# A change to a kernel

A Trainium2 kernel in raw Bass. Each change is traced through the code before it is run; then its result is given, and at the end why.

## The inputs

From the reference program:

~~~python
D_MODEL = 1024
BATCH = 1
SEQ = 1024
DEPTH = 1
DEC_BATCH = 1
DEC_SEQ = 256
PAST_LEN = 128
GRID_W = 64
BLOCK = 128
WINDOW = 128
ROPE_THETA = 10000.0
EPS = 1e-6
NEG_INF = -1e30
A_HEADS = 16
A_KV = 4
A_HD = 64
A_Q = A_HEADS * A_HD
A_KVW = A_KV * A_HD
B_HEADS = 8
B_KV = 2
B_HD = 128
B_Q = B_HEADS * B_HD
B_KVW = B_KV * B_HD
IN_COLS = A_Q + 2 * A_KVW + B_Q + 2 * B_KVW
IN_SPLITS = (A_Q, A_Q + A_KVW, A_Q + 2 * A_KVW, A_Q + 2 * A_KVW + B_Q, A_Q + 2 * A_KVW + B_Q + B_KVW)
N_BRANCH = 2
PK_HEADS = 8
N_KEYS = 128
N_EXPERTS = N_KEYS * N_KEYS
PK_DIM = 256
PK_HALF = PK_DIM // 2
PK_TOPK = 16
PEER_CHUNK = 128
kernel_name = 'hybrid_window_axial_peer_encoder'
_drawn_inputs = setup_inputs
def setup_inputs(seed: int = 0) -> dict:
    key = jax.random.key(seed)
    ks = jax.random.split(key, 20)
    f32 = jnp.float32
    D = D_MODEL
    def nrm(k, shape, scale):
        return jax.random.normal(k, shape, f32) * scale
    return {
        'x_prompt': nrm(ks[0], (BATCH, SEQ, D), 1.0),
        'x_sample': nrm(ks[1], (DEC_BATCH, DEC_SEQ, D), 1.0),
        'g_mix': 1.0 + nrm(ks[2], (DEPTH, D), 0.02),
        'w_in': nrm(ks[3], (DEPTH, D, IN_COLS), D ** -0.5),
        'w_gate': nrm(ks[4], (DEPTH, D, N_BRANCH * D), D ** -0.5),
        'b_gate': nrm(ks[5], (DEPTH, N_BRANCH * D), 0.02),
        'sink': nrm(ks[6], (DEPTH, A_HEADS), 0.5),
        'q_norm_g': 1.0 + nrm(ks[7], (DEPTH, B_HD), 0.02),
        'k_norm_g': 1.0 + nrm(ks[8], (DEPTH, B_HD), 0.02),
        'w_oa': nrm(ks[9], (DEPTH, A_Q, D), A_Q ** -0.5),
        'w_ob': nrm(ks[10], (DEPTH, B_Q, D), B_Q ** -0.5),
        'w_out': nrm(ks[11], (DEPTH, D, D), D ** -0.5),
        'g_ffn': 1.0 + nrm(ks[12], (DEPTH, D), 0.02),
        'w_query': nrm(ks[13], (DEPTH, D, PK_HEADS * PK_DIM), D ** -0.5),
        'sub_keys': nrm(ks[14], (DEPTH, PK_HEADS, 2, N_KEYS, PK_HALF), PK_HALF ** -0.5),
        'expert_u': nrm(ks[15], (DEPTH, N_EXPERTS, D), D ** -0.5),
        'expert_v': nrm(ks[16], (DEPTH, N_EXPERTS, D), PK_HEADS ** -0.5),
        'g_final': 1.0 + nrm(ks[17], (D,), 0.02),
    }
def setup_inputs(seed=0):
    import zlib
    import numpy as np
    out = dict(_drawn_inputs(seed))
    spreads = {}
    factors = {'g_mix': 4.646,
     'b_gate': 8.0,
     'sink': 8.0,
     'q_norm_g': 8.0,
     'k_norm_g': 8.0,
     'g_final': 8.251,
     'g_ffn': 8.0}
    for name, (base, spread) in spreads.items():
        noise = np.random.default_rng([zlib.crc32(name.encode()), seed]).standard_normal(out[name].shape)
        drawn = base * np.exp(spread * noise) if base else spread * noise
        out[name] = __import__('jax').numpy.asarray(drawn.astype(out[name].dtype))
    for name, factor in factors.items():
        out[name] = (out[name] * factor).astype(out[name].dtype)
    return out
~~~

## The kernel

This version passes the check below. Parts that the changes do not touch are left out, as marked.

~~~python
import concourse.bass as bass
from concourse import mybir
from contextlib import ExitStack
F32 = mybir.dt.float32
F32R = mybir.dt.float32r
BF16 = mybir.dt.bfloat16
I32 = mybir.dt.int32
U32 = mybir.dt.uint32
ALU = mybir.AluOpType
ACT = mybir.ActivationFunctionType
AXX = mybir.AxisListType.X
P = 128
D = 1024
KD = D // P
# ... lines 15 to 29 left out
HEADS, KEYS, TOPK = 8, 128, 16
SLOTS = HEADS * TOPK
Q = 32
class Chain:
    def __init__(self, eng, sem):
        self.eng, self.sem = eng, sem
# ... lines 36 to 43 left out
    def leave(self, trips):
        assert self.n == self.per, (self.n, self.per)
# ... lines 46 to 59 left out
    def sem(self, name):
        handle = self.nc.alloc_semaphore(name=f"{self.tag}_{name}")
        self.sems.append(handle)
        return handle
# ... lines 64 to 69 left out
CHUNKS = COLS // CW
ORDER = (2, 3, 4, 5, 0, 1, 6, 7, 8, 9)
CHUNKS_AHEAD = 3
class Hidden:
    def __init__(self, nc, m, kept, tile, experts, g_final, x2, out, ring):
# ... lines 75 to 85 left out
        self.dotted, self.gelued, self.weighted, self.added = (m.sem(n) for n in ("dotted", "gelued", "weighted", "added"))
# ... lines 87 to 100 left out
    def gather_upto(self, pool, slots):
        while self.gathered < slots:
# ... lines 103 to 122 left out
    def add_of(self, dve, s, group):
        nc = self.nc
        if s % group == 0:
            c = slice(s, s + group)
            dve.wait_ge(self.gelued, s + group)
# ... lines 128 to 149 left out
    def gelu(self, act, s, group):
        c = slice(s, s + group)
        act.wait_ge(self.dotted, s + group)
        self.nc.scalar.activation(self.ge[:, c], self.dot[:, c], ACT.Gelu).then_inc(self.gelued, group)
# ... lines 154 to 158 left out
class Plan:
# ... lines 160 to 175 left out
    def added_by(self, place):
        done = list(self.order())[:(place + 1) * self.total // self.places]
        return self.first + sum(stage == "add" for stage, s in done)
# ... lines 179 to 184 left out
    def act(self, bg, act, place):
        for s in self.gelus(place):
            bg.gelu(act, s, self.group)
    def pool(self, bg, pool, place):
        bg.gather_upto(pool, min(SLOTS, self.added_by(place) + bg.RING))
def phase_norm(nc, sems, tag, nt, x, g_mix, ident_d, ident, eps, const_ld, eps_set, hT, load_weights):
    with ExitStack() as ctx:
# ... lines 192 to 201 left out
        with nc.Block() as block:
# ... lines 203 to 252 left out
            def _(pe):
                pe.wait_ge(const_ld, 32)
                for t in range(nt):
# ... lines 256 to 258 left out
                    for k in range(KD):
                        last = nc.tensor.transpose(tp[:, t % 2, k * P:(k + 1) * P], ht[:, t % 2, k * P:(k + 1) * P], ident[:])
                    last.then_inc(h_transposed, 1)
def phase_project(nc, sems, tag, nt, x, g_mix, w_all, ident_d, proj, rope, k_norm_g, state_d, given=None, bg=None):
    with ExitStack() as ctx:
        m = Mem(nc, ctx, sems, tag)
        NL, RB, SIDES = (CHUNKS_AHEAD, 1, 1) if bg else (6, 2, 2)
        hT, w = given or (m.sb("hT", [P, KD, nt * P]), m.sb("w", [P, NL, KD, CW]))
# ... lines 267 to 300 left out
        UNITS = CHUNKS * nt
        plan = Plan(0, SLOTS, UNITS, 1, 1)
        STEP = 5 if nt > 4 else 3
        KEY_LAG = 5 if nt > 4 else 3
        def key_tile(u, stage_of_key):
            t, off = divmod(u - (4 * nt + 1) - stage_of_key, STEP)
            return t if off == 0 and 0 <= t < nt else None
        with nc.Block() as block:
            @block.sync
            def _(sp):
# ... lines 311 to 318 left out
                for u in range(UNITS):
                    c, t = divmod(u, nt)
# ... lines 321 to 343 left out
                if bg:
                    sp.wait_ge(mm_tile, nt * (CHUNKS - 1))
                    bg.load_last(sp, w[:, (CHUNKS - 2) % NL, :, :].rearrange("p (a k) c -> p a (k c)", k=KD // 4))
                    bg.store(sp)
                for s in range(SG):
                    sp.wait_ge(stored[s], 16 * len(range(s, UNITS, SG)))
# ... lines 350 to 359 left out
            def _(act):
                for u in range(UNITS):
                    c, t = divmod(u, nt)
# ... lines 363 to 388 left out
            def _(dve):
# ... lines 390 to 393 left out
                for u in range(UNITS):
                    c, t = divmod(u, nt)
# ... lines 396 to 434 left out
            def _(pe):
                for u in range(UNITS):
                    c, t = divmod(u, nt)
# ... lines 438 to 442 left out
                    for k in range(KD):
                        last = nc.tensor.matmul(acc[:, u % 4, :], hT[:, k, t * P:(t + 1) * P], w[:, c % NL, k, :],
                                                start=(k == 0), stop=(k == KD - 1))
# ... lines 446 to 473 left out
class Early:
    def __init__(self, nc, m, w):
        self.w0, self.ld, self.src = m.sb("w0", [P, KD, 512]), m.sem("ld"), w
    def load(self, sp):
        sp.dma_start(self.w0[:], self.src.rearrange("(k p) c -> p k c", p=P)[:, :, 0:512]).then_inc(self.ld, 16)
class Fills:
    def __init__(self, G, banks, hiding):
        self.number, self.engine, self.count = {}, [], []
        done = [0, 0]
        def add(name, side):
            self.number[name] = len(self.engine)
            done[side] += 1
            self.engine.append(side)
            self.count.append(done[side])
# ... lines 488 to 499 left out
        self.total = done
# ... lines 501 to 513 left out
    def done(self, *name):
        return self.count[self.number[name]]
def phase_attend(nc, tag, nt, proj, rope, masks, sink, q_norm_g, ident_d, state_d, mixed, bg=None, slots=0, early=None):
    sems = []
    with ExitStack() as ctx:
# ... lines 519 to 559 left out
        def target(name):
            kind, i = name[0], name[1]
            if kind == "q":
                return qT[:, i % 2, 4 * name[2]:4 * name[2] + 4, :]
            if kind == "a":
                return pT_a[:, name[2] % 2, :]
            if kind == "b":
                return pT_b[:, 512 * name[3]:512 * name[3] + min(512, KEYS_B - 512 * name[3])]
            return OT[:, 512 * name[2]:512 * name[2] + 512]
        def empty(eng, copy, mine, name):
            if fills.side(*name) != mine:
                return
            kind, i = name[0], name[1]
            eng.wait_ge(t_full, fills.at(*name) + 1)
            if kind == "q" and i >= 2:
                eng.wait_ge(sa_full, BH * (i - 1))
                eng.wait_ge(sb_full, BH * (i - 1))
            if kind == "a" and BH * i + name[2] // 2:
                eng.wait_ge(values_a, BH * i + name[2] // 2)
            if kind == "b" and BH * i + name[2]:
                eng.wait_ge(values_b, BH * i + name[2])
            if kind == "o" and i:
                eng.wait_ge(ot_stored, 16 * i)
            copy(target(name), source(name)).then_inc(t_free[mine], 1)
        with nc.Block() as block:
            @block.sync
            def _(sp):
# ... lines 587 to 608 left out
                for i in range(G):
# ... lines 610 to 616 left out
                    for name in (("o", i, 1), ("o", i, 3)):
                        sp.wait_ge(t_free[fills.side(*name)], fills.done(*name))
# ... lines 619 to 656 left out
            def _(act):
# ... lines 658 to 673 left out
                for i in range(G):
                    for g in range(BH):
# ... lines 676 to 688 left out
                        if bg and g in (1, 5):
                            bg.gelu(act, hidden(i, g - 1), 4)
# ... lines 691 to 773 left out
            def _(pe):
# ... lines 775 to 778 left out
                def moved(*name):
                    pe.wait_ge(t_free[fills.side(*name)], fills.done(*name))
# ... lines 781 to 848 left out
                for i in range(G):
                    for g in range(BH):
# ... lines 851 to 859 left out
                        for kind, j, c in fills.others(i, g, G):
                            (queries if kind == "q" else results)(j, c)
# ... lines 862 to 864 left out
def phase_merge(nc, tag, G, x, mixed, proj, b_gate, w_oa, w_ob, w_out, ident_d, x2, bg=None, first=0, early=None):
    sems = []
    with ExitStack() as ctx:
# ... lines 868 to 870 left out
        wa = (early.w0, m.sb("wa1", [P, KD, 512]))
        wb = tuple(m.sb(f"wb{h}", [P, KD, 512]) for h in range(2))
        wo = m.sb("wo", [P, KD, D])
# ... lines 874 to 897 left out
        with nc.Block() as block:
# ... lines 899 to 1013 left out
            def _(pe):
                def branch(i, h):
                    if h == 0:
                        pe.wait_ge(mix_ld[i % 2], 16 * (i // 2 + 1))
                    for br, w in enumerate((wa, wb)):
# ... lines 1019 to 1022 left out
                        for k in range(KD):
                            last = nc.tensor.matmul(Y[:, br, h * 512:h * 512 + 512],
                                                    mixT[:, i % 2, (br * KD + k) * P:(br * KD + k + 1) * P],
                                                    w[h][:, k, :], start=(k == 0), stop=(k == KD - 1))
                        last.then_inc(y_full, 1)
                def transpose(i):
# ... lines 1029 to 1033 left out
                    for k in range(KD):
                        last = nc.tensor.transpose(tb[:, k * P:(k + 1) * P], merged[:, k * P:(k + 1) * P], ident[:])
                    last.then_inc(m_transposed, 1)
                def project(i):
# ... lines 1038 to 1042 left out
                    for h in range(2):
                        for k in range(KD):
                            last = nc.tensor.matmul(Z[:, h * 512:h * 512 + 512], mT[:, k * P:(k + 1) * P],
                                                    wo[:, k, h * 512:h * 512 + 512], start=(k == 0), stop=(k == KD - 1))
# ... lines 1047 to 1049 left out
def phase_query(nc, tag, x2, g_ffn, w_query, sub_keys, ident_d, iota_d, kept, x_next, g_mix, first_ds, hT_next, w_first):
    sems = []
    with ExitStack() as ctx:
        m = Mem(nc, ctx, sems, tag)
        B = ST
        assert B == 2 and PT_ == HEADS
        ident, iota, gffn, gmix = m.sb("ident", [P, P]), m.sb("iota", [P, TOPK]), m.sb("gffn", [P, D]), m.sb("gmix", [P, D])
        wq, keys = m.sb("wq", [P, 2, KD, 512]), m.sb("keys", [P, 2 * HEADS, KEYS])
        eps = m.sb("eps", [P, 1])
        xn, h_, hT = m.sb("xn", [P, B, D]), m.sb("h", [P, B, D]), m.sb("hT", [P, KD, B * P])
# ... lines 1060 to 1064 left out
        rest = m.sb("rest", [P, B, 2, KEYS])
# ... lines 1066 to 1071 left out
        qp, sc = m.ps("qp", [P, 2, 2, B, P]), m.ps("sc", [P, 2, B, 2, KEYS])
# ... lines 1073 to 1083 left out
        with nc.Block() as block:
# ... lines 1085 to 1172 left out
            def _(dve):
                link = Chain(dve, chain)
                each = range(B)
                def top16(lists):
                    def top8(eight, scores):
                        for vals, index, *rows in lists:
                            last = nc.vector.max(vals[:, eight], rows[scores])
                        link(last)
                        for vals, index, *rows in lists:
                            last = nc.vector.max_index(index[:, eight], vals[:, eight], rows[scores])
                        return last
                    top8(slice(0, 8), 0)
                    for vals, index, scores, left in lists:
# ... lines 1186 to 1190 left out
                def choose(h):
# ... lines 1192 to 1215 left out
                    link(nc.vector.scalar_tensor_tensor(idx[:, :, h * TOPK:(h + 1) * TOPK], sel[:, :, 0, :], float(KEYS),
# ... lines 1217 to 1242 left out
            def _(pe):
                def query(h):
# ... lines 1245 to 1248 left out
                    for p in range(2):
                        c = (2 * (h % 2) + p) * P
                        for k in range(KD):
                            last = nc.tensor.matmul(qp[:, h % 2, p, :, :].rearrange("p b c -> p (b c)"), wq[:, h // 2 % 2, k, c:c + P],
                                                    hT[:, k, :], start=(k == 0), stop=(k == KD - 1))
# ... lines 1254 to 1262 left out
                def transpose_t(t):
# ... lines 1264 to 1266 left out
                    for k in range(KD):
# ... lines 1268 to 1270 left out
                for i in range(B):
                    pe.wait_ge(h_ready, i + 1)
                    for k in range(KD):
# ... lines 1274 to 1286 left out
GATHERED, DENSE = (0, 1, 2, 3, 4), (5, 6, 7)
NORM_ORDER = (0, 5, 6, 7, 1, 2, 3, 4)
TURNED = len(DENSE) * P
JB = 4
EXPERT_CHUNKS = KEYS // JB
PAIR = 2
STEPS = SLOTS // PAIR
BLOCK = 4
LEAD = 5
# ... lines 1296 to 1301 stand in the diff
    def advance(self, k, whole=True):
        for _ in range(k):
            if self.e == len(GATHERED) * (STEPS + 1):
                return
            n, g = divmod(self.e, STEPS + 1)
            self.e += 1
            self.on("step", n, g)
            if g == STEPS:
                self.on("close", n)
                continue
            octet, off = 8 * n + g // 8, g % 8
            heads = {5: (8, 9), 6: (10, 11), 7: (12,)}.get(octet, (octet + LEAD,) if octet > 7 else ())
            for turn, head in enumerate(heads):
                if head >= HEADS * len(GATHERED):
                    continue
                tile, h = divmod(head, HEADS)
                four = slice(h - 3, h + 1)
                if whole and off == 1 + 2 * turn:
                    self.pick(tile, h)
                if not whole and off in (1, 3):
                    self.on("choose", tile, h, off // 2)
                if h % 4 == 3 and off == 5:
                    self.on("decode", tile, four)
                if h % 4 == 3 and off == 6:
                    self.on("soften", tile, four)
                if h % 4 == 3 and off == 7:
                    self.on("gates", tile, four)
    def pick(self, tile, h):
        for part in range(2):
            self.on("choose", tile, h, part)
    def pick_dense(self, tile, h):
        self.pick(tile, h)
        if h % 4 == 3:
            self.on("decode", tile, slice(h - 3, h + 1))
    def walk(self):
        on, first, every = self.on, DENSE[0], slice(0, HEADS)
        ends = {0: 0, 1: 1, 3: 2, 5: 4, 7: 6}
        for v in range(38):
            if v < 32:
                on("query", v)
            if 1 <= v <= 32:
                on("spread_q", v - 1)
            if v == 1:
                on("late")
            if v % 2 == 0 and 2 <= v <= 32:
                on("scores", (v - 2) // 2)
            if v % 2 and 3 <= v <= 33:
                on("spread_s", (v - 3) // 2)
            h, at = divmod(v - 5, 4)
            if 0 <= h < HEADS and at == 0:
                self.pick(GATHERED[0], h)
                if h in ends:
                    on("decode", GATHERED[0], slice(ends[h], h + 1))
                    on("soften", GATHERED[0], slice(ends[h], h + 1))
            if 0 <= h < HEADS and at == 1 and h in ends:
                on("gates", GATHERED[0], slice(ends[h], h + 1))
# ... lines 1358 to 1361 left out
            if v >= 12:
                self.advance(1 + v % 2)
        done = 0
        def blocks(k):
            nonlocal done
            for _ in range(k):
                on("block", done)
                if done:
                    on("spread_b", done - 1)
                done += 1
        def turned(d):
            on("soften", first + d, every)
            self.advance(1)
# ... lines 1375 to 1399 stand in the diff
                on("gelu", last[1])
            elif last:
# ... lines 1402 to 1410 stand in the diff
                spent += cost[kind]
                self.advance(before + round(rest * min(1.0, spent / whole)) - self.e, False)
            if c == 0 or c == EXPERT_CHUNKS:
                settle()
                last = None
            if c < EXPERT_CHUNKS:
                on("mult", c)
# ... lines 1418 to 1424 stand in the diff
        BACK = RING // PAIR
        NQ = P // Q
        NG, ND = len(GATHERED), len(DENSE)
        ident, iota = m.sb("ident", [P, P]), m.sb("iota", [P, P])
        gfin, keys, eps = m.sb("gfin", [P, D]), m.sb("keys", [P, 2 * HEADS, KEYS]), m.sb("eps", [P, 1])
        ring, h2, xr = m.sb("ring", [P, RING, 2 * D]), m.sb("h2", [P, 2, D]), m.sb("xr", [P, D])
        junk = m.sb("junk", [P, 2, D], mybir.dt.bfloat16)
        ysq, yo = m.sb("ysq", [P, 2, D]), m.sb("yo", [P, D])
        hT0, area = m.sb("hT0", [P, KD, 512]), m.sb("area", [P, 16384])
        top, topi = m.sb("top", [P, 2, TOPK]), m.sb("topi", [P, 3, 2, 4, TOPK], U32)
        topb, table = m.sb("topb", [P, 2, 4, TOPK], BF16), m.sb("table", [P, 2, TOPK], BF16)
        rest = m.sb("rest", [P, 2, KEYS])
# ... lines 1437 to 1443 left out
        diag = m.sb("diag", [P, 2, PAIR, Q])
        scl = m.sb("scl", [P, SCL, 2 * KEYS])
        ij_sb, gd_sb, ijgT = m.sb("ij", [P, 2, SLOTS]), m.sb("gd", [P, SLOTS]), m.sb("ijgT", [P, 2, 3, P])
        fold, unfold = m.sb("fold", [P, Q]), m.sb("unfold", [P, 2, Q])
        stat, fin, last3 = m.sb("stat", [P, 3, NT]), m.sb("fin", [P, 3]), m.sb("last3", [P, 3, ND])
        wq = area[:, 0:8192].rearrange("p (b k c) -> p b k c", b=2, k=KD)
        hT1 = area[:, 8192:12288].rearrange("p (k c) -> p k c", k=KD)
# ... lines 1451 to 1455 left out
        built = area[:, 0:8192].rearrange("p (b c j t) -> p b c j t", b=2, c=EXPERT_CHUNKS, j=JB)
# ... lines 1457 to 1459 left out
        oacc = area[:, 0:3072].rearrange("p (t c) -> p t c", t=ND)
        gc = area[:, 3072:6144].rearrange("p (b k j t) -> p b k j t", b=2, k=TURNED // Q, j=JB)
        vt = area[:, 6144:10240].rearrange("p (h j c) -> p h j c", h=2, j=JB)
        ut = area[:, 10240:13312].rearrange("p (b k c) -> p b k c", b=3, k=KD)
        act_e = area[:, 13312:16384].rearrange("p (b j t) -> p b j t", b=2, j=JB)
# ... lines 1465 to 1468 left out
        dx = area[:, 10240:13312].rearrange("p (t c) -> p t c", t=ND)
        dsq = area[:, 13312:16384].rearrange("p (t c) -> p t c", t=ND)
        dy = area[:, 6144:9216].rearrange("p (t c) -> p t c", t=ND)
        acc, wk = m.ps("acc", [P, NQ, 512]), m.ps("wk", [P, 4, 512])
# ... lines 1473 to 1479 left out
        s_stored, built_stored = ([m.sem(f"{n}{b}") for b in range(2)] for n in ("s_stored", "built_stored"))
        scl_free, best_ready, exp_ready = (m.sem(n) for n in ("scl_free", "best_ready", "exp_ready"))
        heads_chosen = [m.sem(f"heads_chosen{n}") for n in range(NG)]
        ij_ready, ij_turned, ij_spread = (m.sem(n) for n in ("ij_ready", "ij_turned", "ij_spread"))
        a_ready, b_ready, gp_full, gp_spread = (m.sem(n) for n in ("a_ready", "b_ready", "gp_full", "gp_spread"))
        h_ld, row_ld = [m.sem(f"h_ld{b}") for b in range(2)], [m.sem(f"row_ld{r}") for r in range(RING)]
        gates_ready, dotted, gelued, weighted, diag_ready, used = (m.sem(n) for n in ("gates_ready", "dotted", "gelued", "weighted", "diag_ready", "used"))
# ... lines 1487 to 1492 stand in the diff
        def place(tile):
            return 1 if tile in DENSE else tile % 2 * 2
        order = []
        Turns(lambda what, *a: order.append(a[:2]) if what == "choose" and a[2] == 0 else None).walk()
        gate_order = []
        Turns(lambda what, *a: gate_order.extend([a] if what == "gates" and a[0] in GATHERED else [])).walk()
        def gates_upto(tile, h):
# ... lines 1500 to 1504 left out
        def vector_b(i):
            return i >= BLOCKS and i % 2 == 1
        def scalar_bs(count):
            return sum(not vector_b(i) for i in range(count))
        def kind_of(tile):
            return 0 if tile in GATHERED else 1 + (tile - DENSE[0]) % 2
# ... lines 1511 to 1523 left out
        with nc.Block() as block:
            @block.sync
            def _(sp):
                picked = 0
                def load_scores(i):
# ... lines 1529 to 1531 left out
                    at = NORM_ORDER.index(tile)
# ... lines 1533 to 1536 left out
                    sp.dma_start(scl[:, i % SCL, :], scores_d[h, at]).then_inc(scl_ld[i % SCL], 16)
# ... lines 1538 to 1544 left out
                def choose(tile, h, part):
                    nonlocal picked
# ... lines 1547 to 1549 left out
                def load_h(n):
# ... lines 1551 to 1554 left out
                    sp.dma_start(h2[:, n % 2, :], h_d[n - 1]).then_inc(h_ld[n % 2], 16)
# ... lines 1556 to 1561 left out
                        sp.dma_start(xr[:], x2[rows(n), :]).then_inc(xr_ld, 16)
                    if g == 6 and n:
                        store(n - 1)
                def store(n):
                    sp.wait_ge(yo_ready, n + 1)
                    sp.dma_start(out[rows(n), :], yo[:]).then_inc(out_stored, 16)
                def load_u(j):
                    if j < 3:
# ... lines 1570 to 1576 stand in the diff
                    sp.dma_start(vt[:, half, :, :], src[:, c * JB:(c + 1) * JB, at:at + 512]).then_inc(v_ld[half], 16)
# ... lines 1578 to 1587 stand in the diff
                    load_v(0, 1)
                def stage1(j):
                    if j + 3 < KEYS:
                        load_u(j + 3)
                def stage2(c, g):
# ... lines 1593 to 1598 stand in the diff
                        load_gates(c + 2)
                def finish():
                    sp.wait_ge(s1_full, KEYS)
                    sp.dma_start(dx, x2[DENSE[0] * P:, :].rearrange("(t p) c -> p t c", p=P)).then_inc(dx_ld, 16)
                    for t in range(ND):
                        sp.wait_ge(dx_ready, t + 1)
                        sp.dma_start(out[rows(DENSE[t]), :], dy[:, t, :]).then_inc(dx_stored, 16)
                def load_x(k):
# ... lines 1607 to 1620 left out
                for k in range(4, 8):
                    sp.wait_ge(h_ready, k + 1)
                    sp.dma_start(h_d[k - 4], hs_[:, k, :]).then_inc(h_stored, 16)
                walk(spread_s=spread_s, choose=choose, step=step, built=all_built, stage1=stage1, stage2=stage2,
# ... lines 1625 to 1627 left out
                sp.wait_ge(dx_stored, 16 * ND)
# ... lines 1629 to 1643 left out
            def _(act):
# ... lines 1645 to 1657 left out
                def spread_q(v):
                    b, p = divmod(v, 2)
# ... lines 1660 to 1662 left out
                    nc.scalar.copy(qT[:, b % 2, p, :], wk[:, v % 2, :]).then_inc(q_ready, 1)
                    if v % 8 == 7 and v // 8 + 2 < 4:
                        load_wq(act, v // 8 + 2)
                def spread_s(b):
                    h, grp = divmod(b, 2)
                    for x in range(2):
# ... lines 1669 to 1671 left out
                        nc.scalar.copy(scs[:, x, :], wk[:, 2 + x, :]).then_inc(s_ready, 1)
                        act.wait_ge(s_ready, 2 * b + x + 1)
                        at = 4 * grp + 2 * x
                        act.dma_start(scores_d[h, at:at + 2].rearrange("y p f -> p y f"),
                                      scs[:, x, :].rearrange("p (y f) -> p y f", y=2)).then_inc(s_stored[x], 16)
                def soften(tile, hs):
                    nonlocal softened
# ... lines 1679 to 1682 left out
                def turn(d):
                    act.wait_ge(ij_turned, d + 1)
                    if d >= 2:
                        act.wait_ge(gp_full, BLOCKS * (d - 1))
                        act.wait_ge(a_ready, BLOCKS * (d - 1))
                    nc.scalar.copy(ijgT[:, d % 2, :, :].rearrange("p a c -> p (a c)"), wk[:, 0, 0:3 * P]).then_inc(ij_spread, 1)
                def build_b(i):
                    d, k = divmod(i, BLOCKS)
                    if k == 0:
                        act.wait_ge(ij_spread, d + 1)
# ... lines 1693 to 1705 left out
                def spread_b(i):
                    k, t = divmod(i, Q // BLOCK)
# ... lines 1708 to 1710 left out
                    nc.scalar.copy(built[:, k % 2, :, :, BLOCK * t:BLOCK * t + BLOCK].rearrange("p c j t -> p (c j) t"),
                                   wk[:, 2 + i % 2, :].rearrange("p (t j) -> p j t", t=BLOCK)).then_inc(gp_spread, 1)
                    if t == Q // BLOCK - 1:
                        act.wait_ge(gp_spread, i + 1)
                        act.dma_start(gates_d.rearrange("c p k f -> p c k f")[:, :, k, :],
                                      built[:, k % 2, :, :, :].rearrange("p c j t -> p c (j t)")).then_inc(built_stored[k % 2], 16)
                def step(n, g):
                    if g < STEPS:
                        act.wait_ge(dotted, SLOTS * n + PAIR * (g + 1))
                        c = slice(PAIR * g, PAIR * (g + 1))
                        nc.scalar.activation(ge[:, c], dot[:, c], ACT.Gelu).then_inc(gelued, 1)
                    if g >= 1:
# ... lines 1723 to 1725 left out
                        act.wait_ge(gelued, STEPS * n + g)
# ... lines 1727 to 1736 left out
                    if n and g == 2:
                        norm_y(n)
                def close(n):
                    act.wait_ge(used, STEPS * (n + 1))
                    if n:
                        act.wait_ge(yo_ready, n)
                    nc.scalar.copy(parts, acc[:]).then_inc(parts_ready, 1)
                def norm_y(count):
# ... lines 1745 to 1759 stand in the diff
                        link(nc.scalar.activation(dsq[:, t, :], dx[:, t, :], ACT.Square, accum_out=last3[:, 0, t:t + 1]))
                        nc.scalar.activation(last3[:, 1, t:t + 1], last3[:, 0, t:t + 1], ACT.Sqrt, bias=eps[:], scale=1.0 / D
                                             ).then_inc(dx_root, 1)
                act.wait_ge(eps_set, 1)
                norm(0)
                for k in range(4):
                    norm(k + 1)
                    spread_h(k)
                for k in range(5, 8):
                    norm(k)
                walk(late=late, spread_q=spread_q, spread_s=spread_s, soften=soften, turn=turn, block=build_b, spread_b=spread_b, step=step,
                     close=close, gelu=gelu, finish=finish)
                norm_y(NG)
            @block.vector
            def _(dve):
# ... lines 1775 to 1780 left out
                def top16(lists):
                    def top8(eight, scores):
                        for vals, index, *some in lists:
                            last = nc.vector.max(vals[:, eight], some[scores])
                        link(last)
                        for vals, index, *some in lists:
                            last = nc.vector.max_index(index[:, eight], vals[:, eight], some[scores])
                        return last
                    top8(slice(0, 8), 0)
                    for vals, index, scores, left in lists:
# ... lines 1791 to 1793 left out
                def choose(tile, h, part):
                    nonlocal picked
                    c, kind = h % 4, kind_of(tile)
                    if part == 0:
                        dve.wait_ge(scl_ld[picked % SCL], 16 * (picked // SCL + 1))
                        top16([(top[:, p, :], topi[:, kind, p, c, :], scl[:, picked % SCL, p * KEYS:(p + 1) * KEYS], rest[:, p, :])
# ... lines 1800 to 1810 left out
                    top16([(best_of(tile)[:, h, :], pos[:, kind, 0, c, :], cand, crest)])
                def decode(tile, hs):
                    n, kind = hs.stop - hs.start, kind_of(tile)
                    c, square = slice(hs.start % 4, hs.start % 4 + n), [P, n, TOPK, TOPK]
                    nc.vector.tensor_copy(topb[:, :, c, :], topi[:, kind, :, c, :])
                    link(nc.vector.tensor_scalar(pos[:, kind, 1, c, :], pos[:, kind, 0, c, :], 3, None, ALU.logical_shift_right))
                    link(nc.vector.tensor_copy(posf[:, :, c, :], pos[:, kind, :, c, :]))
# ... lines 1818 to 1824 left out
                    if tile in DENSE:
                        if tile == DENSE[2] and hs.start == 0:
                            dve.wait_ge(ij_turned, 1)
                        to = ij_of(tile - DENSE[0])[:, :, cols]
# ... lines 1829 to 1836 left out
                    if tile in GATHERED:
                        link(nc.vector.scalar_tensor_tensor(idx[:, tile % 2, cols], to[:, 0, :], float(KEYS), to[:, 1, :], ALU.mult, ALU.add))
# ... lines 1839 to 1843 left out
                def gates(tile, hs):
                    nonlocal gated
                    gated += 1
                    to = gd_of(tile - DENSE[0]) if tile in DENSE else g2[:, tile % 2, :]
# ... lines 1848 to 1858 left out
                def build_a(i):
                    d, k = divmod(i, BLOCKS)
                    if k == 0:
                        dve.wait_ge(ij_spread, d + 1)
# ... lines 1863 to 1866 left out
                    if vector_b(i):
                        wide = [P, BLOCK, KEYS]
# ... lines 1869 to 1891 left out
                    dve.wait_ge(xr_ld, 16 * count)
                    dve.wait_ge(unfolded, count)
                    nc.vector.tensor_tensor(y, tb, xr[:], ALU.add).then_inc(y_ready, 1)
                def norm_y(count):
                    dve.wait_ge(root2, count)
                    link(nc.vector.reciprocal(fin[:, 2:3], fin[:, 1:2]))
                    if count > 1:
                        dve.wait_ge(out_stored, 16 * (count - 1))
# ... lines 1900 to 1906 stand in the diff
                def add(c, g):
                    half, t = divmod(g, ND)
                    o, to = 6 * c + g, oacc[:, t, half * 512:half * 512 + 512]
                    dve.wait_ge(s2_full, o + 1)
                    if c == 0:
                        nc.vector.tensor_copy(to, wk[:, 2 + o % 2, :]).then_inc(added, 1)
                    else:
                        dve.wait_ge(added, o - 5)
                        nc.vector.tensor_tensor(to, to, wk[:, 2 + o % 2, :], ALU.add).then_inc(added, 1)
                def finish():
                    dve.wait_ge(dx_ld, 16)
                    dve.wait_ge(added, 6 * EXPERT_CHUNKS)
                    for t in range(ND):
                        nc.vector.tensor_tensor(dx[:, t, :], dx[:, t, :], oacc[:, t, :], ALU.add).then_inc(dx_added, 1)
                    for t in range(ND):
# ... lines 1922 to 1927 left out
                for k in range(8):
                    norm(k)
                dve.wait_ge(const_ld, 5 * 16)
                nc.vector.tensor_scalar(table[:, 0, :], iota[:, 0:TOPK], 1.0, None, ALU.add)
                link(nc.vector.tensor_scalar(table[:, 1, :], iota[:, 0:TOPK], 1.0 / HALF_ROWS, None, ALU.mult))
                walk(choose=choose, decode=decode, soften=soften, gates=gates, turn=turn, block=build_a, step=step, mult=mult, add=add, finish=finish)
                add_x(NG)
# ... lines 1935 to 1940 stand in the diff
                        pe.wait_ge(hT_ready, k - 1)
                    for c in range(KD):
                        last = nc.tensor.transpose(acc[:, 2 * (k % 2) + c // 4, c % 4 * P:(c % 4 + 1) * P], normed(k)[:, c * P:(c + 1) * P], ident[:])
                    last.then_inc(h_transposed, 1)
                def late():
                    for k in range(4, 8):
                        transpose_h(k)
                def query(v):
                    b, p = divmod(v, 2)
                    h, grp = divmod(b, 2)
# ... lines 1951 to 1957 left out
                    for k in range(KD):
                        last = nc.tensor.matmul(wk[:, v % 2, :], wq[:, h // 2 % 2, k, at:at + P], (hT1 if grp else hT0)[:, k, :],
                                                start=(k == 0), stop=(k == KD - 1))
                    last.then_inc(q_full, 1)
                def scores(b):
# ... lines 1963 to 1965 left out
                    for x in range(2):
                        if b:
                            pe.wait_ge(s_ready, 2 * b + x - 1)
                        for tile in range(2):
                            for p in range(2):
                                at = (2 * x + tile) * P
                                last = nc.tensor.matmul(wk[:, 2 + x, (2 * tile + p) * P:(2 * tile + p + 1) * P], qT[:, b % 2, p, at:at + P],
# ... lines 1973 to 1980 stand in the diff
                        last = nc.tensor.transpose(wk[:, 0, a * P:(a + 1) * P], x, ident[:])
                    last.then_inc(ij_turned, 1)
                def block_(i):
                    pe.wait_ge(a_ready, i + 1)
                    pe.wait_ge(b_ready, scalar_bs(i + 1))
                    if i < 2:
                        pe.wait_ge(s_ready, 32)
                    else:
                        pe.wait_ge(gp_spread, i - 1)
                    for c in range(BLOCK):
                        last = nc.tensor.matmul(wk[:, 2 + i % 2, c * KEYS:(c + 1) * KEYS], onehot_a[:, i % 2 * BLOCK + c, :],
                                                onehot_b[:, i % 2, c, :], start=True, stop=True)
                    last.then_inc(gp_full, 1)
                def step(n, g):
# ... lines 1995 to 1999 left out
                    for half in range(2):
                        for c in range(PAIR):
                            s = PAIR * (g - 1) + c
                            for part in range(NQ):
                                k, at = slice(Q * part, Q * part + Q), Q * (2 * half + c)
                                last = nc.tensor.matmul(acc[at:at + Q, part, :], diag[k, (g - 1) % 2, c, :],
                                                        ring[k, s % RING, D + half * 512:D + half * 512 + 512],
                                                        start=(g == 1), stop=(g == STEPS))
                    last.then_inc(used, 1)
                def close(n):
                    pe.wait_ge(parts_ready, n + 1)
                    for half in range(2):
                        for part in range(NQ):
                            last = nc.tensor.matmul(tb[Q * part:Q * part + Q, half * 512:half * 512 + 512],
# ... lines 2014 to 2023 stand in the diff
                                                start=(k == 0), stop=(k == KD - 1))
                    last.then_inc(s1_full, 1)
                def stage2(c, g):
                    half, t = divmod(g, ND)
                    o = 6 * c + g
                    if g == 0:
                        pe.wait_ge(multed, c + 1)
                    if t == 0:
                        pe.wait_ge(v_ld[half], 16 * (c + 1))
                    if o < 2:
                        pe.wait_ge(gp_spread, ND * BLOCKS)
                    else:
                        pe.wait_ge(added, o - 1)
                    for j in range(JB):
                        last = nc.tensor.matmul(wk[:, 2 + o % 2, :], act_e[:, c % 2, j, t * P:(t + 1) * P], vt[:, half, j, :],
                                                start=(j == 0), stop=(j == JB - 1))
                    last.then_inc(s2_full, 1)
# ... lines 2041 to 2043 left out
                walk(late=late, query=query, scores=scores, turn=turn, block=block_, step=step, close=close, stage1=stage1, stage2=stage2)
def build(nc, x, g_mix, w_all, b_gate, sink, q_norm_g, k_norm_g, w_oa, w_ob, w_out, g_ffn, w_query,
          sub_keys, experts, u_turned, g_final, rope, masks, ident, iota, fold, unfold, out):
    def scratch(name, shape, dt=F32):
        return nc.dram_tensor(name, shape, dt, kind="Internal").ap()
    proj, mixed, x2 = scratch("proj_dram", (TOK, COLS)), scratch("mixed_dram", (TOK, 2 * D)), scratch("x2_dram", (TOK, D))
    kept = [scratch("kept_h_dram", (TOK, D)), scratch("kept_idx_dram", (TOK, SLOTS), I32), scratch("kept_g_dram", (TOK, SLOTS))]
    def parts(prompt):
        rows = slice(SAMPLE, TOK) if prompt else slice(0, SAMPLE)
        tag, nt = ("prompt", PT_) if prompt else ("sample", ST)
        state = (scratch(tag + "_kta_dram", (P, AKV, (nt + 2) * P)), scratch(tag + "_ktb_dram", (P, BKV, nt * P)),
                 scratch(tag + "_rb_dram", (P, nt, NB_)))
        return tag, nt, state, [ap[rows, :] for ap in (x, proj, mixed, x2, out, rope, masks)], [ap[rows, :] for ap in kept]
    def attend(part, *hidden):
        tag, nt, state, (x_, proj_, mixed_, x2_, out_, rope_, masks_), kept_ = part
        phase_attend(nc, tag + "_att", nt, proj_, rope_, masks_, sink, q_norm_g, ident, state, mixed_, *hidden)
    def merge(part, *hidden):
        tag, nt, state, (x_, proj_, mixed_, x2_, out_, rope_, masks_), kept_ = part
        phase_merge(nc, tag + "_mrg", nt, x_, mixed_, proj_, b_gate, w_oa, w_ob, w_out, ident, x2_, *hidden)
    def project(part, given, bg):
        tag, nt, state, (x_, proj_, mixed_, x2_, out_, rope_, masks_), kept_ = part
        sems = []
        phase_project(nc, sems, tag + "_proj", nt, x_, g_mix, w_all, ident, proj_, rope_, k_norm_g, state, given, bg)
        release(nc, sems)
    def mix(part):
# ... lines 2069 to 2075 stand in the diff
        def __enter__(self):
            tag, nt, state, (x_, proj_, mixed_, x2_, out_, rope_, masks_), kept_ = self.part
            return Hidden(nc, Mem(nc, self.ctx, self.sems, f"{tag}_hid{self.tile}"), kept_, self.tile, experts, g_final, x2_, out_,
                          self.ring)
        def __exit__(self, *failed):
            self.ctx.close()
            release(nc, self.sems)
    sample, prompt = parts(False), parts(True)
# ... lines 2084 to 2087 left out
    with ExitStack() as normed:
        m = Mem(nc, normed, sems, "normed")
        given = m.sb("hT", [P, KD, PT_ * P]), m.sb("w", [P, CHUNKS_AHEAD, KD, CW])
# ... lines 2091 to 2102 left out
def kernel(x_prompt, x_sample, g_mix, w_in, w_gate, b_gate, sink, q_norm_g, k_norm_g, w_oa, w_ob, w_out,
# ... lines 2104 to 2123 left out
    fold = np.tile(np.eye(Q, dtype=np.float32), (P // Q, 1))
    unfold = np.zeros((P, 2, Q), np.float32)
    for half in range(2):
        unfold[2 * Q * half:2 * Q * (half + 1), half, :] = fold[:2 * Q]
    arrays = {
# ... lines 2129 to 2132 left out
        "sub_keys": np.asarray(sub_keys)[0].reshape(2 * HEADS, KEYS, P).transpose(2, 0, 1),
        "experts": np.concatenate([expert_u[0], expert_v[0]], 1),
        "u_turned": np.asarray(expert_u)[0].reshape(KEYS, KEYS, KD, P).transpose(1, 3, 2, 0).reshape(KEYS, P, D),
# ... lines 2136 to 2141 left out
    for name, a in arrays.items():
        a = np.ascontiguousarray(a)
        ins[f"in_{name}_dram"] = a
        args.append(nc.dram_tensor(f"in_{name}_dram", a.shape, F32, kind="ExternalInput").ap())
    args.append(nc.dram_tensor("out_0_dram", (TOK, D), F32, kind="ExternalOutput").ap())
# ... lines 2147 to 2149 left out
~~~

## The check

Each version is built for the chip and then run in the instruction-level simulator with its race detector on. The run must end, and the outputs must be finite and agree with the reference within bounds. A version can fail by a data race, a semaphore race, a deadlock, NaN or inf, wrong values, a read of memory that it has not written, or a refusal by the build. The simulator fills memory that was never written with NaN and refuses most reads of bytes that still belong to an earlier tile.

## Change 1, to the kernel above

~~~diff
--- before.py
+++ after.py
@@ -1296,6 +1296,11 @@
 ROW, HALF_ROWS = 16, 8
 CANDS = ROW + (HALF_ROWS - 1) * HALF_ROWS + TOPK - HALF_ROWS
 BLOCKS = P // BLOCK
+AHEAD = tuple(range(0, EXPERT_CHUNKS, 4))
+UNITS = [JB * c + u for c in AHEAD for u in range(JB)]
+UNITS += [j for j in range(KEYS) if j // JB not in AHEAD]
+def last_unit(c):
+    return UNITS.index(JB * c + JB - 1) + 1
 class Turns:
     def __init__(self, on):
         self.on, self.e = on, 0
@@ -1375,25 +1380,36 @@
             on("gates", first + d, every)
             on("turn", d)
             self.advance(1)
+        unit = 0
+        def unit_ahead():
+            nonlocal unit
+            on("stage1", unit)
+            if unit:
+                on("gelu", unit - 1)
+            unit += 1
         turned(0)
         for k in range(HEADS):
             self.pick_dense(first + 2, k)
             for _ in range(2):
                 blocks(2)
                 self.advance(1)
+                if k >= 2:
+                    unit_ahead()
+                self.advance(1)
         for d in (1, 2):
             turned(d)
-            for k in range(BLOCKS // 4):
+            for k in range(BLOCKS // 2):
                 blocks(2)
-                self.advance(k % 2 if d == 1 else 1)
-                blocks(2)
-                self.advance(1 - k % 2)
+                self.advance(1)
+                if (k * 5 + 5) // 8 > k * 5 // 8:
+                    unit_ahead()
+        on("gelu", unit - 1)
         on("spread_b", done - 1)
         on("built")
-        assert done == len(DENSE) * BLOCKS
+        assert done == len(DENSE) * BLOCKS and unit == JB * len(AHEAD)
         before, rest = self.e, len(GATHERED) * (STEPS + 1) - self.e
         cost = {"1": 5.2, "2": 3.5}
-        whole = EXPERT_CHUNKS * (4 * cost["1"] + 6 * cost["2"])
+        whole = (EXPERT_CHUNKS - len(AHEAD)) * 4 * cost["1"] + EXPERT_CHUNKS * 6 * cost["2"]
         spent, last = 0.0, None
         def settle():
             if last and last[0] == "1":
@@ -1402,9 +1418,9 @@
                 on("add", *last[1:])
         for c in range(EXPERT_CHUNKS + 1):
             for kind, u in (("1", 0), ("1", 1), ("2", 0), ("2", 1), ("1", 2), ("2", 2), ("2", 3), ("1", 3), ("2", 4), ("2", 5)):
-                if c == (EXPERT_CHUNKS if kind == "1" else 0):
+                if (c == EXPERT_CHUNKS or c in AHEAD) if kind == "1" else c == 0:
                     continue
-                unit = ("1", JB * c + u) if kind == "1" else ("2", c - 1, u)
+                unit = ("1", UNITS.index(JB * c + u)) if kind == "1" else ("2", c - 1, u)
                 on("stage1" if kind == "1" else "stage2", *unit[1:])
                 settle()
                 last = unit
@@ -1418,7 +1434,7 @@
         on("finish")
         self.advance(rest, False)
 def phase_mixed(nc, tag, x2, g_ffn, w_query, sub_keys, experts, u_turned, g_final, ident_d, iota_d, fold_d, unfold_d,
-                scores_d, h_d, gates_d, out):
+                scores_d, h_d, gates_d, acts_d, out):
     with ExitStack() as ctx:
         m = Mem(nc, ctx, [], tag)
         RING, SCL = 8, 3
@@ -1487,6 +1503,7 @@
         xr_ld, parts_ready, unfolded, y_ready, root2 = (m.sem(n) for n in ("xr_ld", "parts_ready", "unfolded", "y_ready", "root2"))
         yo_ready, out_stored = m.sem("yo_ready"), m.sem("out_stored")
         u_ld, v_ld, gc_ld = [m.sem(f"u_ld{b}") for b in range(3)], [m.sem(f"v_ld{b}") for b in range(2)], [m.sem(f"gc_ld{b}") for b in range(2)]
+        act_stored, act_ld = m.sem("act_stored"), m.sem("act_ld")
         s1_full, ge_ready, multed, s2_full, added = (m.sem(n) for n in ("s1_full", "ge_ready", "multed", "s2_full", "added"))
         dx_ld, dx_added, dx_root, dx_ready, dx_stored = (m.sem(n) for n in ("dx_ld", "dx_added", "dx_root", "dx_ready", "dx_stored"))
         act_chain, chain = m.sem("act_chain"), m.sem("chain")
@@ -1570,7 +1587,7 @@
                         sp.wait_ge(s_full, 32)
                     else:
                         sp.wait_ge(s1_full, j - 2)
-                    sp.dma_start(ut[:, j % 3, :, :], u_turned[j].rearrange("p (k c) -> p k c", k=KD)).then_inc(u_ld[j % 3], 16)
+                    sp.dma_start(ut[:, j % 3, :, :], u_turned[UNITS[j]].rearrange("p (k c) -> p k c", k=KD)).then_inc(u_ld[j % 3], 16)
                 def load_v(c, half):
                     src = experts.rearrange("(i j) c -> i j c", j=KEYS)
                     at = D + half * 512
@@ -1578,10 +1595,14 @@
                 def load_gates(c):
                     sp.dma_start(gc[:, c % 2, :, :, :].rearrange("p k j t -> p k (j t)"),
                                  gates_d[c]).then_inc(gc_ld[c % 2], 16)
+                def load_act(c):
+                    sp.wait_ge(act_stored, 16 * len(AHEAD))
+                    sp.dma_start(act_e[:, c % 2, :, :], acts_d[AHEAD.index(c)]).then_inc(act_ld, 16)
                 def all_built():
                     for b in range(2):
                         sp.wait_ge(built_stored[b], 16 * (TURNED // Q // 2))
                     load_gates(0)
+                    load_act(0)
                     load_gates(1)
                     sp.wait_ge(gp_full, ND * BLOCKS)
                     load_v(0, 0)
@@ -1593,6 +1614,8 @@
                     if g % 3 == 2 and c + 1 < EXPERT_CHUNKS:
                         sp.wait_ge(s2_full, 6 * c + g + 1)
                         load_v(c + 1, g // 3)
+                    if g == 5 and c + 2 in AHEAD:
+                        load_act(c + 2)
                 def mult(c):
                     if c + 2 < EXPERT_CHUNKS:
                         sp.wait_ge(multed, c + 1)
@@ -1745,15 +1768,24 @@
                     act.wait_ge(y_ready, count)
                     link(nc.scalar.activation(sqj, y, ACT.Square, accum_out=fin[:, 0:1]))
                     nc.scalar.activation(fin[:, 1:2], fin[:, 0:1], ACT.Sqrt, bias=eps[:], scale=1.0 / D).then_inc(root2, 1)
-                def gelu(j):
-                    c = j // JB
-                    act.wait_ge(s1_full, j + 1)
-                    if j == 0:
+                def gelu(q):
+                    c, u = divmod(UNITS[q], JB)
+                    act.wait_ge(s1_full, q + 1)
+                    if q == 0:
                         for x in range(2):
                             act.wait_ge(s_stored[x], 16 * 16)
-                    if j % JB == 0 and c >= 2:
-                        act.wait_ge(s2_full, 6 * (c - 1))
-                    nc.scalar.activation(act_e[:, c % 2, j % JB, :], wk[:, j % 2, 0:TURNED], ACT.Gelu).then_inc(ge_ready, 1)
+                    if c in AHEAD:
+                        b = 0
+                        if u == 0 and q:
+                            act.wait_ge(act_stored, 16 * (q // JB))
+                    else:
+                        b = c % 2
+                        if u == 0 and c >= 2:
+                            act.wait_ge(s2_full, 6 * (c - 1))
+                    nc.scalar.activation(act_e[:, b, u, :], wk[:, q % 2, 0:TURNED], ACT.Gelu).then_inc(ge_ready, 1)
+                    if c in AHEAD and u == JB - 1:
+                        act.wait_ge(ge_ready, q + 1)
+                        act.dma_start(acts_d[q // JB], act_e[:, 0, :, :]).then_inc(act_stored, 16)
                 def finish():
                     for t in range(ND):
                         act.wait_ge(dx_added, t + 1)
@@ -1900,7 +1932,10 @@
                     nc.vector.scalar_tensor_tensor(yo[:], y, fin[:, 2:3], gfin[:], ALU.mult, ALU.mult).then_inc(yo_ready, 1)
                     dve.wait_ge(yo_ready, count)
                 def mult(c):
-                    dve.wait_ge(ge_ready, JB * (c + 1))
+                    if c in AHEAD:
+                        dve.wait_ge(act_ld, 16 * (AHEAD.index(c) + 1))
+                    else:
+                        dve.wait_ge(ge_ready, last_unit(c))
                     dve.wait_ge(gc_ld[c % 2], 16 * (c // 2 + 1))
                     e = act_e[:, c % 2, :, :].rearrange("p j (k t) -> p j k t", t=Q)
                     nc.vector.tensor_tensor(e, e, gc[:, c % 2, :, :, :].rearrange("p k j t -> p j k t"), ALU.mult).then_inc(multed, 1)
@@ -1935,6 +1970,7 @@
                 norm_y(NG)
             @block.tensor
             def _(pe):
+                units = turned = 0
                 def transpose_h(k):
                     pe.wait_ge(h_ready, k + 1)
                     if k >= 2:
@@ -1973,8 +2009,12 @@
                                                         keys[:, b // 2 * 2 + p, :], start=True, stop=True)
                         last.then_inc(s_full, 1)
                 def turn(d):
+                    nonlocal turned
+                    turned = d + 1
                     pe.wait_ge(ij_ready, d + 1)
                     pe.wait_ge(q_ready, 32)
+                    if units:
+                        pe.wait_ge(ge_ready, units)
                     if d:
                         pe.wait_ge(ij_spread, d)
                     for a, x in enumerate((ij_of(d)[:, 0, :], ij_of(d)[:, 1, :], gd_of(d))):
@@ -2014,10 +2054,12 @@
                                                     unfold[:, half, :], parts[:, part, :], start=True, stop=True)
                     last.then_inc(unfolded, 1)
                 def stage1(j):
+                    nonlocal units
+                    units = j + 1
                     pe.wait_ge(u_ld[j % 3], 16 * (j // 3 + 1))
-                    if j < 2:
-                        pe.wait_ge(ij_spread, ND)
-                    else:
+                    if j % 2 == 0:
+                        pe.wait_ge(ij_spread, turned)
+                    if j >= 2:
                         pe.wait_ge(ge_ready, j - 1)
                     for k in range(KD):
                         last = nc.tensor.matmul(wk[:, j % 2, 0:TURNED], ut[:, j % 3, k, :], hT_dense[:, k, :],
@@ -2069,7 +2111,8 @@
         tag, nt, state, (x_, proj_, mixed_, x2_, out_, rope_, masks_), kept_ = part
         phase_mixed(nc, tag + "_exp", x2_, g_ffn, w_query, sub_keys, experts, u_turned, g_final, ident, iota, fold, unfold,
                     scratch("scores_dram", (HEADS, PT_, P, 2 * KEYS)), scratch("h_dram", (len(GATHERED) - 1, P, D)),
-                    scratch("gates_dram", (EXPERT_CHUNKS, P, TURNED // Q, JB * Q)), out_)
+                    scratch("gates_dram", (EXPERT_CHUNKS, P, TURNED // Q, JB * Q)),
+                    scratch("acts_dram", (len(AHEAD), P, JB, TURNED)), out_)
     class Hiding:
         def __init__(self, part, tile, ring):
             self.part, self.tile, self.ring, self.ctx, self.sems = part, tile, ring, ExitStack(), []
~~~

### Trace

1. Diff inventory.
- Constants: `AHEAD` = chunks 0, 4, ..., 28; `UNITS`; `last_unit`.
- `Turns.walk`: 32 stage-1 units are issued among the blocks, with `gelu` one unit behind; the cost split changes; the later loop skips AHEAD chunks for stage 1.
- `phase_mixed`: new DRAM argument `acts_d`, new semaphores `act_stored` and `act_ld`.
- SP: `load_u` indexes `UNITS[j]`; new `load_act`, called in `all_built` and in `stage2`.
- ACT: `gelu(q)` writes `act_e[:, 0]` for AHEAD chunks and stores it to `acts_d`.
- DVE: `mult` waits `act_ld` or `ge_ready`.
- PE: counters `units` and `turned`; `turn` waits `ge_ready`; `stage1` waits `ij_spread` by `turned`. PSUM banks `wk[:, 0]` and `wk[:, 1]`.
- `mix`: scratch `acts_dram`.

2. Counts. EXPERT_CHUNKS = 128/4 = 32, so AHEAD has 8 members and 32 units come first in `UNITS`. In the first loop k = 2..7 issues two units each, giving 12. In each of d = 1, 2 the test `(k * 5 + 5) // 8 > k * 5 // 8` over 16 k is true 80//8 = 10 times, giving 20. The total is 32. Blocks: 8·2·2 = 32, then 2·16·2 = 64, total 96 = 3·BLOCKS. Both halves of the assertion hold.

3. Does the permutation stay consistent? `load_u(j)` brings key column `UNITS[j]`, PE's `stage1(j)` consumes buffer j % 3, and `gelu(q)` decodes `divmod(UNITS[q], JB)`. For q = 0..3 that is chunk 0, u = 0..3; q = 4 is chunk 4, u = 0; q = 32 is key 4, chunk 1, u = 0. `last_unit(1)` = index of 7, plus 1 = 36, which is the count after q = 35. The numbering closes.

4. Is `act_e[:, 0]` overwritten before its store ends? At q = 4, `act.wait_ge(act_stored, 16 * (q // JB))` waits 16, the first store's full count. The store itself follows `act.wait_ge(ge_ready, q + 1)`, so its source is complete. This reuse is ordered. Shapes: `acts_d` is (8, P, 4, 384), matching `act_e[:, 0, :, :]`, and a plain fp32 DMA from ACT is legal.

5. Bank use at the first trips. `stage1(0)` writes `wk[:, 0, 0:384]`, which ACT's `turn(0)` copies out. With `turned` = 1, `pe.wait_ge(ij_spread, turned)` waits for that copy. Bank 1 was last read by `spread_q`, and PE's `turn(0)` waited `q_ready` at 32. From j = 2 on, `pe.wait_ge(ge_ready, j - 1)` waits for the GELU that read the same bank two units before. These accesses are ordered.

6. Next, the new wait in PE's `turn`: `if units: pe.wait_ge(ge_ready, units)`. At `turn(0)` no unit has run, so it is skipped. At `turn(1)` the last unit was j = 11, hence `units = j + 1` = 12 and PE waits for `ge_ready` ≥ 12.

Who has issued those 12 increments? `unit_ahead` does `on("stage1", unit)` and then `on("gelu", unit - 1)`. Unit 0 emits no GELU; unit 11 emits `gelu(10)`. After 12 units, ACT's stream holds `gelu(0)` through `gelu(10)`: 11 increments.

7. Question: is `gelu(11)` placed on ACT before ACT needs anything from PE's `turn(1)`? The walk after the first loop goes directly to `for d in (1, 2): turned(d)`. That helper runs `on("soften", ...)`, `on("gates", ...)`, `on("turn", d)`, `self.advance(1)`. None of them is a GELU event of the dense path. `gelu(11)` appears only inside the next `unit_ahead`, after `stage1(12)`, and the flush `on("gelu", unit - 1)` comes only after both d loops.

ACT's own `turn(1)` starts with `act.wait_ge(ij_turned, d + 1)`, value 2. `ij_turned` reaches 2 only from `last.then_inc(ij_turned, 1)` at the end of PE's `turn(1)`.

So PE stands at `ge_ready` ≥ 12 with the value at 11. ACT stands at `ij_turned` ≥ 2 with the value at 1, and `gelu(11)` lies behind that wait in ACT's stream. The Trainium skill's architecture page gives each engine its own instruction stream and synchronises engines only by semaphores; ACT cannot pass its own wait to reach `gelu(11)`.

8. Can anything break the cycle? `ge_ready` is incremented only by `gelu`'s activation in the printed code. The `step` events on ACT use `gelued`, another semaphore. The body of the helper `walk(...)` is left out, but both engines receive their handlers by event name, and `on` is called in a single order, printed from `turned(0)` on. The change adds no handler that pulls a GELU forward. The same gap would recur at `turn(2)`: 22 units, 21 GELUs emitted.

9. Was PE's wait already satisfiable by the waits in `stage1`? `stage1(11)` needs only `ge_ready` ≥ 10, so PE does reach `turn(1)` with one unit outstanding. The stall therefore occurs at that point on every schedule.

10. Remaining places. `load_act(0)` waits `act_stored` = 128, all eight stores, then increments `act_ld` to 16. `load_act(c + 2)` at g = 5 is preceded by `sp.wait_ge(s2_full, 6 * c + g + 1)` whenever c + 1 < 32, and g % 3 == 2 holds at 5, so stage 2 of chunk c has finished with that half. `mult` waits 16·(index + 1); successive `act_ld` loads are separated by those waits. The initial `load_u` calls and some of the other tenants of `area` lie in lines left out, so overlap with early `act_e` or `ut` writes cannot be decided here.

11. Weighing. The index maps, the buffer reuse and the reload path hold on the printed lines. The cycle between PE's `turn(1)` and ACT's `turn(1)` is unconditional: PE needs the twelfth GELU, which ACT has queued behind its wait for PE. A race from hidden aliases is only possible, while this stall is certain. The forecast is that the run hangs in `phase_mixed` at the second dense tile's turn.

Verdict before the run: it deadlocks (chance of passing: 3 in 100).

### Result

The version deadlocked.

~~~text
DeadlockException: Deadlock detected!
simulate(): machine quiescent with 7 timeline(s) still parked — deadlock:
  Core 0: PE waits for ACT, ACT waits for PE.
  Core 0: PE is stuck at I-30550 (EventSemaphore, just before kernel.py:2021): prompt_exp_ge_ready (Sem178) is 11 and must be >= 12. ACT I-19709 (Activation, kernel.py:1785) would add 1, but comes 39 instructions after I-19649, where ACT is stuck; 116 more instructions would add to it.
  Core 0: ACT is stuck at I-19649 (TensorCopy, kernel.py:1711): prompt_exp_ij_turned (Sem139) is 1 and must be >= 2. PE I-30553 (Matmult, kernel.py:2021) would add 1, but comes 3 instructions after I-30550, where PE is stuck; 1 more instruction would add to it.
  Core 0: SP is stuck at I-15498 (DMACopy, kernel.py:1590): prompt_exp_s1_full (Sem177) is 12 and must be >= 13. PE I-30643 (Matmult, kernel.py:2065) would add 1, but comes 80 instructions after I-30550, where PE is stuck; 115 more instructions would add to it.
  Core 0: DVE is stuck at I-24865 (EventSemaphore, just before kernel.py:1905): prompt_exp_ij_spread (Sem140) is 1 and must be >= 2. ACT I-19649 (TensorCopy, kernel.py:1711) would add 1, but ACT is stuck at it; 1 more instruction would add to it.
  Core 0: PL is stuck at I-16573 (RegisterMove, just before kernel.py:1663): prompt_exp_used (Sem160) is 72 and must be >= 73. PE I-30570 (Matmult, kernel.py:2045) would add 1, but comes 19 instructions after I-30550, where PE is stuck; 247 more instructions would add to it.
~~~

## Trying a fix

Steps 6 to 9 found it: PE's `prompt_exp_ge_ready` stays at 11 of 12, ACT's `prompt_exp_ij_turned` at 1 of 2. The added wait counts `gelu(11)`, which reads bank 1, while `turn` overwrites only bank 0, last read by `gelu(10)`. Waiting for the last even unit suffices, at `turn(2)` too.

~~~diff
--- before.py
+++ after.py
@@ -2015,5 +2015,5 @@
                     pe.wait_ge(q_ready, 32)
                     if units:
-                        pe.wait_ge(ge_ready, units)
+                        pe.wait_ge(ge_ready, units - 1 + units % 2)
                     if d:
                         pe.wait_ge(ij_spread, d)
~~~

The waits become 11 at `turn(1)` and 21 at `turn(2)`; both GELUs precede ACT's matching turn, and bank 0 stays ordered. `stage1(12)` and `stage1(22)` still wait for the copy through `ij_spread`, `stage1(13)` for `gelu(11)`. The printed reload counts close as well. The remaining risk is a hidden tenant of `area` under the early `ut` or `act_e`, or a fault past the stall; a pass is still likelier. Chance of passing: 80 in 100.

The patched version passed the check.

The run confirms that waiting for 11 and 21 GELUs instead of 12 and 22 removes the stall and that no second fault hid behind it in simulation; the patched version was not run on a chip. The patch cures the fault and gives up none of the change: the last odd unit may stay pending across a `turn`. Its odd-`units` branch was never exercised and would stall again; emitting the pending GELU before `turned(d)` is another place to mend.

## Why change 1 failed

The rule comes from the code and the message: an in-order stream cannot reach an increment that lies behind its own wait, so a new wait may demand only increments that the other engine can reach without anything that is issued behind the new wait. The Trainium skill's architecture page gives each engine its own stream, joined only by semaphores, so a chip would hang as well (not run).

Before the change every stage-1 unit came after the last `turn`, the first two units waited for `ij_spread` at `ND`, and `turn` needed no wait for a GELU.

The trace in hindsight. Steps 6 and 7 decided it, and the message confirms both values. Its "116 more instructions" agrees with 128 − 12. Step 8 leaned on the left-out `walk(...)` helper and `on` order; the 39-instruction distance settles that. Its further claim, 22 units against 21 GELUs at `turn(2)`, was not run, since the stall came first; the patched version covers it by asking for 21 there. Step 10's open doubt, early `ut` and `act_e` writes against other tenants of `area`, is not settled by the deadlock; the patched version keeps those accesses and the check accepts them in simulation.

To carry over. When a software-pipelined stage is moved among other events and a new wait demands every unit issued so far, count the consumer's increments already queued at that point, and check that the new wait demands no more than those, and that none of them lies behind a wait that only an instruction after the new wait can satisfy. A wait for something issued before the new wait, such as `gelu`'s own wait for `s1_full`, is harmless. Then ask which units really used the buffer that the wait guards.
